# A change to a kernel

A Trainium2 kernel in Tile. Each change is traced through the code before it is run; then its result is given, and at the end why.

## The inputs

From the reference program:

~~~python
D_MODEL = 1024
BATCH = 1
SEQ = 2048
DEPTH = 1
HEAD_DIM = 128
DN_HEADS = D_MODEL // 256
DN_WIDTH = DN_HEADS * HEAD_DIM
CONV_WIDTH = 4
CHUNK = 64
SWA_GROUPS = ((128, 1), (512, 4), (2048, 16))
N_GROUPS = 3
SWA_HEADS = D_MODEL // 256
SWA_WIDTH = SWA_HEADS * HEAD_DIM
ROPE_DIM = HEAD_DIM // 4
ROPE_THETA = 500000.0
N_BRANCHES = 2
EPS = 1e-6
NEG_INF = -1e30
IN_SIZES = (3 * DN_WIDTH, DN_WIDTH, DN_HEADS, DN_HEADS,
            N_GROUPS * SWA_WIDTH, N_GROUPS * SWA_WIDTH, N_GROUPS * SWA_WIDTH, SWA_WIDTH,
            N_BRANCHES * D_MODEL)
IN_COLS = sum(IN_SIZES)
kernel_name = "hybrid_gated_deltanet_dilated_swa_block"
_drawn_inputs = setup_inputs
def setup_inputs(seed: int = 0) -> dict:
    key = jax.random.key(seed)
    ks = jax.random.split(key, 13)
    f32 = jnp.float32
    x = jax.random.normal(ks[0], (BATCH, SEQ, D_MODEL), f32)
    norm_w = 1.0 + 0.02 * jax.random.normal(ks[1], (DEPTH, D_MODEL), f32)
    w_in = jax.random.normal(ks[2], (DEPTH, D_MODEL, IN_COLS), f32) * D_MODEL ** -0.5
    conv_w = jax.random.normal(ks[3], (DEPTH, CONV_WIDTH, 1, 3 * DN_WIDTH), f32) * CONV_WIDTH ** -0.5
    dn_a_log = jnp.log(jax.random.uniform(ks[4], (DEPTH, DN_HEADS), f32, 1.0, 16.0))
    dn_dt_bias = 0.1 * jax.random.normal(ks[5], (DEPTH, DN_HEADS), f32)
    dn_norm_w = 1.0 + 0.02 * jax.random.normal(ks[6], (DEPTH, HEAD_DIM), f32)
    q_norm_w = 1.0 + 0.02 * jax.random.normal(ks[7], (DEPTH, N_GROUPS, HEAD_DIM), f32)
    k_norm_w = 1.0 + 0.02 * jax.random.normal(ks[8], (DEPTH, N_GROUPS, HEAD_DIM), f32)
    w_branch_dn = jax.random.normal(ks[9], (DEPTH, DN_WIDTH, D_MODEL), f32) * DN_WIDTH ** -0.5
    w_branch_swa = jax.random.normal(ks[10], (DEPTH, SWA_WIDTH, D_MODEL), f32) * SWA_WIDTH ** -0.5
    w_out = jax.random.normal(ks[11], (DEPTH, D_MODEL, D_MODEL), f32) * D_MODEL ** -0.5
    return {"x": x, "norm_w": norm_w, "w_in": w_in, "conv_w": conv_w, "dn_a_log": dn_a_log,
            "dn_dt_bias": dn_dt_bias, "dn_norm_w": dn_norm_w, "q_norm_w": q_norm_w, "k_norm_w": k_norm_w,
            "w_branch_dn": w_branch_dn, "w_branch_swa": w_branch_swa, "w_out": w_out}
def setup_inputs(seed=0):
    import zlib
    import numpy as np
    out = dict(_drawn_inputs(seed))
    spreads = {}
    factors = {'norm_w': 5.165,
     'dn_a_log': 3.44,
     'dn_dt_bias': 8.0,
     'dn_norm_w': 8.0,
     'q_norm_w': 8.0,
     'k_norm_w': 8.0}
    for name, (base, spread) in spreads.items():
        noise = np.random.default_rng([zlib.crc32(name.encode()), seed]).standard_normal(out[name].shape)
        drawn = base * np.exp(spread * noise) if base else spread * noise
        out[name] = __import__('jax').numpy.asarray(drawn.astype(out[name].dtype))
    for name, factor in factors.items():
        out[name] = (out[name] * factor).astype(out[name].dtype)
    return out
~~~

## The kernel

This version passes the check below. Parts that the changes do not touch are left out, as marked.

~~~python
import numpy as np
from contextlib import ExitStack
import concourse.bass as bass
from concourse import mybir
F32 = mybir.dt.float32
F32R = mybir.dt.float32r
AF = mybir.ActivationFunctionType
ALU = mybir.AluOpType
PSUM = bass.MemoryType.PSUM
P = 128
T = 2048
D = 1024
KT = D // P
NB = 4
H = 4
G = 3
# ... lines 17 to 38 left out
def dr(ap, off, dims):
    return bass.AP(tensor=ap.tensor, offset=ap.offset + off, ap=[list(d) for d in dims])
class Net:
# ... lines 42 to 46 left out
    def setup(self):
        tc, nc, ctx, i = self.tc, self.nc, self.ctx, self.i
        self.cp = cp = ctx.enter_context(tc.tile_pool(name="const", bufs=1))
        hp = ctx.enter_context(tc.tile_pool(name="hp", bufs=1))
# ... lines 51 to 69 left out
        self.qks = [[self.scratch(f"qks{h}{g}", [T, 256]) for g in range(G)] for h in range(H)]
        self.vs = [self.scratch(f"vs{g}", [T, 512]) for g in range(G)]
# ... lines 72 to 74 left out
        self.oscr = self.scratch("oscr", [T, G, H, 130])
        self.osd = self.scratch("osd", [T, H * P])
        self.mscr = self.scratch("mscr", [8, P, 8, 256])
        self.wpk = {(n, x): self.scratch(f"wpk{n}{x}", [P, 4, 512]) for n in ("T1", "T4") for x in range(2)}
    def split(self, raw, h, l, eng):
        self.nc.scalar.activation(h, raw, AF.Copy)
        eng.tensor_tensor(out=l, in0=raw, in1=h.bitcast(F32), op=ALU.subtract)
# ... lines 82 to 111 left out
    def x_chan(self, m):
        if m < 8:
            t = self.xp.tile([P, 4, 264], F32, name="xc", bufs=4)
        else:
            t = self.ap.tile([P, 4, 264], F32, name="wr", bufs=5)
# ... lines 117 to 120 left out
    def x_stat(self, m):
        nc = self.nc
        xt = self.xt.pop(m)
# ... lines 124 to 128 left out
    def x_diag(self, m):
        dg = self.dg[m] = self.up.tile([P, P], F32, name="dg", bufs=2)
        self.nc.scalar.activation(dg, self.ident, AF.Identity, scale=self.st.pop(m)[:, 1:2])
    def x_rows(self, m):
        pt = self.ps.tile([P, 512], F32, name="tp", bufs=2)
        self.nc.tensor.matmul(pt[:, :P], self.ones, self.dg.pop(m), start=True, stop=True)
# ... lines 135 to 162 left out
    def x_low(self, m, half, eng):
        op, h, l = self.xs[m][half]
        h4, l4 = (a.rearrange("p (a b) c -> p a b c", b=2) for a in (h, l))
        eng.tensor_tensor(out=l4, in0=self.x_part(m, half), in1=h4.bitcast(F32), op=ALU.subtract)
# ... lines 167 to 169 left out
    def x_sums(self, m, part):
        V = self.nc.vector
        a11, a12, a21, a22 = (self.x_part(n, half) for n in (m - 1, m) for half in range(2))
        if part == 0:
            self.xsum = {}
        def new(op, x, y, how):
            s = self.xsum[op] = self.held().bitcast(F32).rearrange("p (a b c) -> p a b c", b=2, c=P)
            V.tensor_tensor(out=s, in0=x, in1=y, op=how)
        if part == 0:
            new("S1", a21, a22, ALU.add)
            new("S2", self.xsum["S1"], a11, ALU.subtract)
        elif part == 1:
            new("S4", a12, self.xsum["S2"], ALU.subtract)
        else:
            new("S3", a11, a21, ALU.subtract)
            self.xc.pop(m - 1)
            self.xc.pop(m)
    def x_put(self, m, op):
        nc = self.nc
        s = self.xsum[op]
        j = ORDER[m] % 4
        h, l = (a[:, :, j * P:(j + 1) * P].rearrange("p (a b) c -> p a b c", b=2) for a in self.slot(op))
        nc.scalar.activation(h, s, AF.Copy)
        nc.gpsimd.tensor_tensor(out=l, in0=s, in1=h.bitcast(F32), op=ALU.subtract)
    def up_setup(self, up):
        nc = self.nc
        self.rope = up.tile([P, 16, 2, 32], F32, name="rope", bufs=1)
        self.wqk = up.tile([P, G, 2, P], F32, name="wqk", bufs=1)
        self.junk = up.tile([P, P], F32, name="junk", bufs=1)
        for j, nm in enumerate(("q_norm_w", "k_norm_w")):
            nc.sync.dma_start(self.wqk[:, :, j, :], dr(self.i[nm], 0, [[0, P], [P, G], [1, P]]))
        nc.sync.dma_start(self.rope, self.i["rope"])
    def sp_setup(self, sp):
        nc = self.nc
        self.sp = sp
        self.mask = sp.tile([P, 384], F32, name="mask", bufs=1)
        nc.sync.dma_start(self.mask, self.i["mask"])
# ... lines 207 to 212 stand in the diff
        for _ in range(count):
            self.nc.tensor.matmul(pr[:, :256], self.wz[:, 0:128], self.wz, start=True, stop=True)
    def where(self, gi):
        if gi < 4 or 60 <= gi < 64:
            return "f", gi % 60
        return (divmod(gi - 4, 7) if gi < 60 else divmod(gi - 8, 7))
    def w_load(self, u, name):
        kind, g, hs = self.seq[u][1:] if u != "f" else ("v", 2, None)
        i, c = int(name[1]) - 1, int(name[2]) - 1
        raw = self.raw[u, name] = self.ap.tile([P, 4, 264], F32, name="wr", bufs=5)
        cols = [(C_SV + g * 512 + c * 256, 256)] if kind == "v" else [(C_SQ + g * 512 + hs[c] * P, P), (C_SK + g * 512 + hs[c] * P, P)]
        if u == "f" and c == 0:
            cols.append((C_AB, 8))
        x = 0
        for col, n in cols:
            self.nc.sync.dma_start(raw[:, :, x:x + n], dr(self.i["w_in"], i * 512 * NIN + col, [[NIN, P], [P * NIN, 4], [1, n]]))
            x += n
    def w_sums(self, gi):
        u, i = self.where(gi)
        V, r = self.nc.vector, self.raw
        sub = lambda o, a, b: V.tensor_tensor(out=o[:, :, :256], in0=a[:, :, :256], in1=b[:, :, :256], op=ALU.subtract)
        if i == 1:
            r[u, "T1"] = b11 = r.pop((u, "B11"))
            sub(b11, r[u, "B12"], b11)
            t2 = r[u, "T2"] = self.ap.tile([P, 4, 264], F32, name="wr", bufs=5)
            sub(t2, r[u, "B22"], b11)
        elif i == 3:
            r[u, "T3"] = b12 = r.pop((u, "B12"))
            sub(b12, r[u, "B22"], b12)
        elif i == 5:
            r[u, "T4"] = t2 = r.pop((u, "T2"))
            sub(t2, r.pop((u, "B21")), t2)
    def w_name(self, gi):
        u, i = self.where(gi)
        return (u, FN[i]) if u == "f" else (u, PROD[i][3])
    def w_high(self, gi):
# ... lines 249 to 252 left out
    def w_low(self, gi, eng=None):
# ... lines 254 to 257 left out
        eng.tensor_tensor(out=l, in0=self.raw[u, name][:, :, :w], in1=h.bitcast(F32), op=ALU.subtract)
        if u == "f" or name in ("T1", "T3", "T4", "B22"):
            self.raw.pop((u, name))
# ... lines 261 to 266 left out
    def w_ahead(self, gi):
# ... lines 268 to 276 left out
        if u != "f" and self.seq[u][0]:
            if gi < 66:
                h, l = (self.ap.tile([P, 4, 264], F32, name="wr", bufs=5)[:, :, :256].bitcast(F32R) for _ in range(2))
# ... lines 280 to 304 left out
    def consume(self, u, tok, c, b, pr, add=None):
# ... lines 306 to 334 left out
                                               in1=self.wqk[:, g, j % 2, :], op0=ALU.mult, op1=ALU.mult)
        def turn():
            G = nc.gpsimd
            t1 = self.up.tile([P, 4, 2, 16], F32, name="t1", bufs=1)
            t2 = self.up.tile([P, 4, 2, 16], F32, name="t2", bufs=1)
            x = rec.rearrange("p a (q d) -> p (a q) d", d=P)[:, :, 0:32].rearrange("p a (b c) -> p a b c", c=16)
            rope = self.rope[:, t:t + 2].rearrange("p a q c -> p (a q) c")
            cb = rope[:, :, 0:16].unsqueeze(2).to_broadcast([P, 4, 2, 16])
            sb = rope[:, :, 16:32].unsqueeze(2).to_broadcast([P, 4, 2, 16])
            G.tensor_tensor(out=t1, in0=x, in1=cb, op=ALU.mult)
            G.tensor_tensor(out=t2, in0=x, in1=sb, op=ALU.mult)
            G.tensor_tensor(out=x[:, :, 0, :], in0=t1[:, :, 0, :], in1=t2[:, :, 1, :], op=ALU.subtract)
            G.tensor_tensor(out=x[:, :, 1, :], in0=t1[:, :, 1, :], in1=t2[:, :, 0, :], op=ALU.add)
            nc.sync.dma_start(dr(self.qks[h][g], t * P * 256, [[256, P], [P * 256, 2], [1, 256]]), rec)
        if wait:
            self.at(wait, square)
        else:
            square()
        self.at(wait + 6, scale)
        self.at(wait + 8, turn)
    def evict(self, u, i, b, pr):
        nc, hold = self.nc, self.hold
        if i == 0:
            t = hold["p1", b] = self.held().bitcast(F32)
            nc.scalar.activation(t, pr, AF.Copy)
        elif i in (1, 3):
            n = "u2" if i == 1 else "u3"
            t = hold[n, b] = self.held().bitcast(F32)
            nc.vector.tensor_tensor(out=t, in0=pr, in1=hold["p1", b], op=ALU.add)
        elif i == 2:
            self.consume(u, 0, 0, b, pr)
        else:
            n, tok, c = {4: ("u3", 1, 1), 5: ("p1", 1, 0), 6: ("u2", 0, 1)}[i]
            self.consume(u, tok, c, b, pr, hold.pop((n, b)))
    def unit(self, u):
        nc = self.nc
        if u in (1, 2, 3):
# ... lines 372 to 377 stand in the diff
            self.w_ahead(gi + 2)
            if first:
                acc[tgt] = [self.ps.tile([P, 512], F32, name="mm", bufs=4) for _ in range(2)]
            ah, al = self.slot(op)
            wh, wl = self.W.pop(gi)
            for b in range(2):
                pr = acc[tgt][b]
                for jj in range(2):
                    cs = slice((2 * b + jj) * P, (2 * b + jj + 1) * P)
                    o = pr[:, jj * 256:(jj + 1) * 256]
                    for k in range(4):
                        mm = lambda x, y, **kw: nc.tensor.matmul(o, x, y, skip_group_check=True, **kw)
                        mm(ah[:, k, cs], wh[:, k, :], start=first and jj == 0 and k == 0, stop=False)
                        mm(ah[:, k, cs], wl[:, k, :], start=False, stop=False)
                        mm(al[:, k, cs], wh[:, k, :], start=False, stop=(k == 3))
                        if k % 2:
                            self.hook()
                self.evict(u, i, b, pr)
            if nxt is None:
                if op in HOME:
                    self.restore(1 - p, HOME[op], *SLOT[op])
                if i == 6:
                    self.restore(p, "A21", *SLOT["A21"])
    def x_plan(self, base, p):
        def on(tick, fn):
            self.at(max(1, base + tick - self.tick), fn)
        def event(m):
            self.x_home(m)
            self.x_scale(m, self.x_rows(m), 0, KT)
        for idx in range(8):
            m, t = 8 * p + idx, 8 * idx
            early = t - 4 if p and idx == 1 else t
            if p:
                on(10 * idx - 96, lambda m=m, idx=idx: (self.x_stat(m), self.x_nat(m + 1) if idx < 7 else None))
                on(early - 15, lambda m=m: self.x_diag(m))
            elif idx > 1:
                on(early - 20, lambda m=m, idx=idx: (self.x_stat(m), self.x_nat(m + 1) if idx < 7 else None))
                on(early - 15, lambda m=m: self.x_diag(m))
# ... lines 416 to 421 left out
            if p or idx:
                on(early - 11, lambda m=m: event(m))
                on(early - 7, lambda m=m: (self.x_high(m, 0), self.x_high(m, 1)))
                on(early - 6, lambda m=m: (self.x_low(m, 0, self.nc.vector), self.x_low(m, 1, self.nc.gpsimd)))
# ... lines 426 to 471 left out
    def first_unit(self, p):
# ... lines 473 to 484 left out
        ws = [self.W.pop(g0 + j) for j in range(2)]
        for n, (m, half) in enumerate(parts):
            t = ORDER[m]
            if half == 0:
                prs[m] = [self.ps.tile([P, 512], F32, name="mm", bufs=4) for _ in range(2)]
            if half and len(ws) < 4:
                ws += [self.W.pop(g0 + j) for j in (2, 3)]
# ... lines 492 to 508 left out
            if half:
                pr = prs.pop(m)
                self.xs.pop(m)
# ... lines 512 to 528 left out
    def a_trans(self, a):
        nc = self.nc
        pt = self.ps.tile([P, 512], F32, name="tp", bufs=2)
# ... lines 532 to 537 left out
        else:
            h, l = (self.kq[:, j, a["slot"]::2 - a["slot"], :] for j in range(2))
            nc.scalar.activation(h, src, AF.Copy)
            self.at(1, lambda: nc.vector.tensor_tensor(out=l, in0=src, in1=h.bitcast(F32), op=ALU.subtract))
    def a_score(self, a):
        nc, sp, slot = self.nc, self.sp, a["slot"]
        lo, hi = a["span"] = (0, 256) if a["prev"] else (slot * P, slot * P + P)
        sc = self.ps.tile([P, 512], F32, name="sc", bufs=self.scb)
# ... lines 546 to 557 left out
        self.at(1, lambda: nc.scalar.activation(p[:, lo:hi], p[:, lo:hi], AF.Exp, bias=ol[:, 128:129], scale=-1.0,
                                                accum_out=ol[:, 129:130]))
    def a_ptrans(self, a):
        nc, sp, (lo, hi) = self.nc, self.sp, a["span"]
        pt = self.ps.tile([P, 512], F32, name="tp", bufs=2)
# ... lines 563 to 566 left out
    def a_pv(self, a):
        nc, g, u, slot = self.nc, a["g"], a["i"], a["slot"]
        po = self.ps.tile([P, 512], F32, name="po", bufs=1)
        if a["prev"]:
            nc.tensor.matmul(po[:, :P], a["pT"][:, P - slot * P:256 - slot * P], a["prev"]["v"], start=True, stop=False)
        nc.tensor.matmul(po[:, :P], a["pT"][:, slot * P:slot * P + P], a["v"], start=not a["prev"], stop=True)
        ol = a["ol"]
        row = G * H * 130
        off, st = ((128 * u, 1), (512 * (u % 4) + u // 4, 4), (u, 16))[g]
        def out():
            nc.vector.tensor_copy(ol[:, :P], po[:, :P])
            nc.sync.dma_start(dr(self.oscr, off * row + (g * H + a["h"]) * 130, [[st * row, P], [1, 130]]), ol)
        self.at(1, out)
    def att_add(self, h, g, items, step):
        for u, has, pre in items:
# ... lines 582 to 599 left out
    def att_step(self):
        step = self.step
        self.step += 1
        at = {step - a["at"]: a for a in self.att}
        if -3 in at:
            self.a_load(at[-3])
        for d, fn in ((1, self.a_score), (0, self.a_trans), (2, self.a_ptrans), (3, self.a_pv)):
            a = at.get(d)
# ... lines 608 to 610 left out
    def at(self, delay, fn):
        self.ev.append((self.tick + delay, len(self.ev), fn))
# ... lines 613 to 626 left out
    def c_load(self, u):
        raws = self.craw[u] = []
        for k in (0, 4):
            if u < 2:
                t = self.ap.tile([P, 4, 264], F32, name="wr", bufs=5)
# ... lines 632 to 641 left out
    def cunits(self, fns, pre, tail):
# ... lines 643 to 645 left out
        for u, n in order:
# ... lines 647 to 651 left out
            pr = self.ps.tile([P, 512], F32, name="mm", bufs=3)
# ... lines 653 to 670 left out
    def dn_setup(self, sm, dp):
        nc, i = self.nc, self.i
        self.dp = dp
        self.cw = sm.tile([P, 12, 4], F32, name="cw", bufs=1)
        for j in range(4):
            nc.sync.dma_start(self.cw[:, :, j], dr(i["conv_w"], j * 1536, [[1, P], [P, 12]]))
        self.cmask = sm.tile([P, P], F32, name="cmask", bufs=1)
        nc.sync.dma_start(self.cmask, i["cmask"])
        col = lambda n: sm.tile([P, 64], F32, name=n, bufs=1)
# ... lines 680 to 682 left out
    def ab_math(self):
        nc, i, dp = self.nc, self.i, self.dp
        with self.tc.tile_pool(name="abp", bufs=1) as ap:
            tt = lambda n, w=P: ap.tile([64, w], F32, name=n)
            B, A = tt("B"), tt("A")
            pt = self.ps.tile([P, 512], F32, name="tp", bufs=2)
# ... lines 689 to 697 left out
            nc.scalar.activation(ea, ea, AF.Exp)
# ... lines 699 to 702 left out
            nc.scalar.activation(u, u, AF.Exp, scale=-1.0)
# ... lines 704 to 720 left out
            V.tensor_tensor(out=u, in0=gc, in1=s2, op=ALU.subtract)
            V.tensor_tensor(out=e, in0=y, in1=u, op=ALU.subtract)
            V.tensor_tensor(out=u, in0=gc, in1=u, op=ALU.subtract)
            V.tensor_tensor(out=s2, in0=s2, in1=u, op=ALU.subtract)
# ... lines 725 to 729 left out
            nc.scalar.activation(B, B, AF.Exp, scale=-1.0)
# ... lines 731 to 736 left out
            nc.scalar.activation(e1, e1, AF.Exp)
            V.scalar_tensor_tensor(out=e2, in0=ng, scalar=gc[:, P - 1:P], in1=nl, op0=ALU.add, op1=ALU.add)
            nc.scalar.activation(e2, e2, AF.Exp, bias=u[:, P - 1:P])
            V.tensor_copy(e3, e1[:, 127:128].to_broadcast([64, P]))
            pt = self.ps.tile([P, 512], F32, name="tp", bufs=2)
# ... lines 742 to 773 left out
    def e_chain(self, h, period, n=0, wait=4):
# ... lines 775 to 780 left out
        def mask():
            nc.gpsimd.tensor_tensor(out=gcb[:, 1], in0=gcb[:, 1],
                                    in1=self.cmask.unsqueeze(1).to_broadcast([P, 4, P]), op=ALU.add)
        def diff():
            E = self.E[h, n] = dp.tile([P, 4, P], F32, name="E", bufs=4)
            for t in range(4):
                c = h * 16 + n * 4 + t
                nc.vector.scalar_tensor_tensor(out=E[:, t, :], in0=gcb[:, 0, t], scalar=self.ngc[:, c:c + 1],
                                               in1=gcb[:, 1, t], op0=ALU.add, op1=ALU.add)
        def expo():
            E = self.E[h, n]
            for t in range(4):
                c = h * 16 + n * 4 + t
                nc.scalar.activation(E[:, t, :], E[:, t, :], AF.Exp, bias=self.nlc[:, c:c + 1])
# ... lines 795 to 799 left out
    def k_block(self, h, n, pr):
# ... lines 801 to 807 left out
        def pe(t0):
            pt = self.ps.tile([P, 512], F32, name="tp", bufs=2)
# ... lines 810 to 818 left out
        def fin():
            cs = slice(h * 16 + n * 4, h * 16 + n * 4 + 4)
            G = nc.gpsimd
            G.tensor_scalar(out=ss[:, 0:4], in0=ss[:, 0:4], scalar1=4 * EPS, scalar2=None, op0=ALU.add)
            G.tensor_tensor(out=ss[:, 4:8], in0=ss[:, 0:4], in1=self.mhalf[:, 0:4], op=ALU.pow)
            G.tensor_tensor(out=ss[:, 8:12], in0=ss[:, 4:8], in1=self.beta[:, cs], op=ALU.mult)
            G.tensor_scalar(out=self.vss[:, cs], in0=ss[:, 8:12], scalar1=0.5, scalar2=None, op0=ALU.mult)
            G.tensor_tensor(out=ss[:, 8:12], in0=ss[:, 8:12], in1=ss[:, 4:8], op=ALU.mult)
            G.tensor_scalar(out=self.nbr[:, cs], in0=ss[:, 8:12], scalar1=-1.0, scalar2=None, op0=ALU.mult)
            G.tensor_tensor(out=self.ksn[:, cs], in0=self.nbr[:, cs], in1=self.egc[:, cs], op=ALU.mult)
# ... lines 829 to 831 left out
    def q_block(self, h, n, pr):
# ... lines 833 to 841 left out
        def prep(t0):
# ... lines 843 to 845 left out
            for j, src in enumerate((kv, qv)):
                nc.scalar.activation(kqh[:, :, j, :], src[:, t0:t0 + 2, :], AF.Copy)
                nc.gpsimd.tensor_tensor(out=kql[:, :, j, :], in0=src[:, t0:t0 + 2, :], in1=kqh[:, :, j, :].bitcast(F32),
                                        op=ALU.subtract)
        def pe(t0):
            E = self.E[h, n]
            kqh, kql = kq[t0]
            pt = self.ps.tile([P, 512], F32, name="tp", bufs=2)
            pk = self.ps.tile([P, 512], F32, name="sc", bufs=2)
# ... lines 855 to 864 left out
            nc.vector.tensor_tensor(out=la[:, t0:t0 + 2], in0=pk.rearrange("p (a b c) -> p a b c", b=2, c=P),
                                    in1=E[:, t0:t0 + 2, :].unsqueeze(2).to_broadcast([P, 2, 2, P]),
# ... lines 867 to 874 left out
        def fin():
            cs = slice(h * 16 + n * 4, h * 16 + n * 4 + 4)
            G = nc.gpsimd
            G.tensor_scalar(out=ss[:, 0:4], in0=ss[:, 0:4], scalar1=4 * EPS, scalar2=None, op0=ALU.add)
            G.tensor_tensor(out=ss[:, 4:8], in0=ss[:, 0:4], in1=self.mhalf[:, 0:4], op=ALU.pow)
            G.tensor_scalar(out=self.cq[:, cs], in0=ss[:, 4:8], scalar1=SCALE, scalar2=None, op0=ALU.mult)
# ... lines 881 to 885 left out
    def v_block(self, h, n, pr):
# ... lines 887 to 892 left out
        def pe():
            pt = self.ps.tile([P, 512], F32, name="tp", bufs=2)
            for t in range(4):
                nc.tensor.transpose(pt[:, t * P:(t + 1) * P], vT[:, t * P:(t + 1) * P], self.ident)
            for t in range(4):
                c = h * 16 + n * 4 + t
                nc.scalar.activation(vs[:, t, :], pt[:, t * P:(t + 1) * P], AF.Identity, scale=self.vss[:, c:c + 1])
            self.recput(n, h, R_VS, P, vs)
        self.at(7, pe)
    def nb_out(self):
        nc = self.nc
        pt = self.ps.tile([P, 512], F32, name="tp", bufs=2)
        nc.tensor.transpose(pt[:64, :P], self.nbr, self.ident)
        t = self.dp.tile([64, P], F32, name="nbt", bufs=1)
        nc.vector.tensor_copy(t, pt[:64, :P])
        nc.sync.dma_start(dr(self.nbscr, 0, [[P, 64], [1, P]]), t)
    def inverse(self, ip, done):
        nc = self.nc
        M = ip.tile([P, 64, 64], F32, name="M", bufs=1)
        Z = ip.tile([P, 4096], F32, name="Z", bufs=1)
        nb = ip.tile([P, 64], F32, name="nb", bufs=1)
        nc.sync.dma_start(nb, dr(self.nbscr, 0, [[64, P], [1, 64]]))
        nc.sync.dma_start(Z, dr(self.lscr, 0, [[4096, P], [1, 4096]]))
        V = nc.vector
        V.tensor_tensor(out=M, in0=Z.rearrange("p (j i) -> p i j", i=64), in1=nb.unsqueeze(2).to_broadcast([P, 64, 64]),
                        op=ALU.mult)
        V.memset(M[:, 0, :], 0.0)
        V.memset(M[:, 0, 0:1], 1.0)
        def row(i):
            if i == 64:
                nc.sync.dma_start(dr(self.vscr, 0, [[4096, P], [1, 4096]]), M.rearrange("p c i -> p (c i)"))
                zt = Z.rearrange("p (i c) -> p i c", c=64)
                for r in (slice(0, 32), slice(32, 64)):
                    V.tensor_copy(zt[:, r, :], M.rearrange("p c i -> p i c")[:, r, :])
                nc.sync.dma_start(dr(self.tscr, 0, [[4096, P], [1, 4096]]), Z)
                done()
                return
            pr = Z[:, :i * i].rearrange("p (c j) -> p c j", j=i)
            V.tensor_tensor(out=pr, in0=M[:, 0:i, 0:i], in1=M[:, i, 0:i].unsqueeze(1).to_broadcast([P, i, i]), op=ALU.mult)
# ... lines 932 to 938 stand in the diff
        nc = self.nc
        S = [qp.tile([P, P], F32, name=f"S{h}", bufs=1) for h in range(H)]
        for h in range(H):
            nc.gpsimd.memset(S[h], 0.0)
        vb = [qp.tile([P, H, P], F32, name=f"vb{j}", bufs=1) for j in range(2)]
        lo = [qp.tile([64, H, 64], F32, name=f"lo{j}", bufs=1) for j in range(2)]
        for j in range(2):
            nc.gpsimd.memset(vb[j], 0.0)
        t1 = [qp.tile([64, H, 64], F32, name=f"t1{j}", bufs=1) for j in range(2)]
        rec = {}
        def load(t):
            rec[t] = r = qp.tile([P, H, RECW], F32, name="rec", bufs=2)
            src = lambda col, w: dr(self.rec, t * P * H * RECW + col, [[H * RECW, P], [RECW, H], [1, w]])
            nc.sync.dma_start(r[:, :, 0:256], src(0, 256))
            nc.sync.dma_start(r[:, :, R_AT:RECW], src(R_AT, RECW - R_AT))
            nc.sync.dma_start(lo[t % 2],
                              dr(self.rec, t * P * H * RECW + R_LO, [[H * RECW, 64], [RECW, H], [1, 64]]))
            nc.sync.dma_start(t1[t % 2], dr(self.tscr, t * 2 * 4096, [[64, 64], [32 * 4096, H], [1, 64]]))
            for s in (0, 1):
                nc.sync.dma_start(vb[t % 2][s * 64:(s + 1) * 64, :, s * 64:(s + 1) * 64],
                                  dr(self.vscr, (t * 2 + s) * 4096, [[64, 64], [32 * 4096, H], [1, 64]]))
        def prep(t, half):
            if t == 16:
                return
            v, l = vb[t % 2], lo[t % 2]
            if half == 0:
                pz = self.ps.tile([P, 512], F32, name="sc", bufs=2)
                for h in range(H):
                    nc.tensor.matmul(pz[64:P, h * 64:h * 64 + 64], l[0:64, h, :], t1[t % 2][:, h, :], start=True, stop=True)
                z = self.zs = qp.tile([P, H, 64], F32, name="zs", bufs=1)
                nb = self.nbr.rearrange("p (h t) -> p h t", t=16)[:, :, t]
                nc.vector.tensor_tensor(out=z[64:P], in0=pz[64:P, 0:256].rearrange("p (h c) -> p h c", c=64),
                                        in1=nb[64:P].unsqueeze(2).to_broadcast([64, H, 64]), op=ALU.mult)
            else:
                pz = self.ps.tile([P, 512], F32, name="sc", bufs=2)
                for h in range(H):
                    nc.tensor.matmul(pz[0:64, h * 64:h * 64 + 64], self.zs[64:P, h, :], v[64:P, h, 64:P],
                                     start=True, stop=True)
                nc.scalar.activation(v[0:64, :, 64:P], pz[0:64, 0:256].rearrange("p (h c) -> p h c", c=64), AF.Copy)
        def stage(t, g, st, x):
            hs = (2 * g, 2 * g + 1)
            r = rec[t]
            cc = lambda a, h: a[:, h * 16 + t:h * 16 + t + 1]
            sl = lambda j, o=0: slice(o + j * P, o + j * P + P)
            if st == 0:
                p1 = self.ps.tile([P, 512], F32, name="sc", bufs=2)
                qs = x["qs"] = qp.tile([P, 256], F32, name="qs", bufs=2)
                rr = x["r"] = qp.tile([P, 256], F32, name="rr", bufs=2)
                for j, h in enumerate(hs):
                    nc.tensor.matmul(p1[:, sl(j)], r[:, h, R_KT:R_KT + P], S[h], start=True, stop=True)
                for j, h in enumerate(hs):
                    nc.tensor.matmul(p1[:, sl(j, 256)], r[:, h, R_QT:R_QT + P], S[h], start=True, stop=True)
                for j, h in enumerate(hs):
                    nc.vector.scalar_tensor_tensor(out=rr[:, sl(j)], in0=p1[:, sl(j)], scalar=cc(self.ksn, h),
                                                   in1=r[:, h, R_VS:R_VS + P], op0=ALU.mult, op1=ALU.add)
                for j, h in enumerate(hs):
                    nc.scalar.activation(qs[:, sl(j)], p1[:, sl(j, 256)], AF.Identity, scale=cc(self.egc, h))
            elif st == 1:
                p2 = x["p2"] = self.ps.tile([P, 512], F32, name="tp", bufs=2)
                for j, h in enumerate(hs):
                    nc.tensor.matmul(p2[:, sl(j)], vb[t % 2][:, h, :], x["r"][:, sl(j)], start=True, stop=True)
# ... lines 1000 to 1006 stand in the diff
                    nc.vector.scalar_tensor_tensor(out=S[h], in0=S[h], scalar=cc(self.eglb, h), in1=p4[:, sl(j)],
                                                   op0=ALU.mult, op1=ALU.add)
                for j, h in enumerate(hs):
                    nc.tensor.matmul(x["p2"][:, sl(j, 256)], r[:, h, R_AT:R_AT + P], x["vn"][:, sl(j)],
                                     start=True, stop=True)
                o = x["qs"]
                nc.vector.tensor_tensor(out=o, in0=x["p2"][:, 256:512], in1=o, op=ALU.add)
                os = qp.tile([P, 256], F32, name="os", bufs=2)
                ss = qp.tile([P, 8], F32, name="oss", bufs=2)
                for j, h in enumerate(hs):
                    nc.scalar.activation(os[:, sl(j)], o[:, sl(j)], AF.Square, accum_out=ss[:, j:j + 1])
                G = nc.gpsimd
                cqv = self.cq.rearrange("p (h t) -> p h t", t=16)[:, 2 * g:2 * g + 2, t]
                G.tensor_tensor(out=ss[:, 2:4], in0=cqv, in1=cqv, op=ALU.mult)
                G.tensor_tensor(out=ss[:, 2:4], in0=ss[:, 2:4], in1=ss[:, 0:2], op=ALU.mult)
                G.tensor_scalar(out=ss[:, 2:4], in0=ss[:, 2:4], scalar1=1.0 / P, scalar2=EPS, op0=ALU.mult, op1=ALU.add)
                G.tensor_tensor(out=ss[:, 4:6], in0=ss[:, 2:4], in1=self.mhalf[:, 0:2], op=ALU.pow)
                G.tensor_tensor(out=ss[:, 6:8], in0=ss[:, 4:6], in1=cqv, op=ALU.mult)
                for j, h in enumerate(hs):
                    nc.vector.tensor_scalar(out=os[:, sl(j)], in0=o[:, sl(j)], scalar1=ss[:, 6 + j:7 + j], scalar2=None,
                                            op0=ALU.mult)
                nc.sync.dma_start(dr(self.odn, t * P * 512 + g * 256, [[512, P], [1, 256]]), os)
        load(0)
        load(1)
        xs = {}
        def go(t, st):
            for g in (0, 1):
                stage(t, g, st, xs.setdefault((t, g), {}))
            if st:
                prep(t + 1, st - 1)
            if st == 2:
                rec.pop(t)
                if t + 2 < 16:
                    load(t + 2)
                t, st = t + 1, -1
            if t < 16:
# ... lines 1043 to 1083 left out
                   self.nc.gpsimd if (k0 and m % 2) else self.nc.vector)
    def wo_chunk(self, c):
        nc, V = self.nc, self.nc.vector
        cs = slice(c * P, (c + 1) * P)
        r = {}
        for n in FN:
            r[n] = self.rawp.tile([P, 4, P], F32, name="raw") if n[2] == "1" else self.fp.tile([P, 4, P], F32, name="raw2", bufs=3)
            off = (int(n[1]) - 1) * 512 * D + (int(n[2]) - 1) * 512 + c * P
            nc.sync.dma_start(r[n], dr(self.i["w_out"], off, [[D, P], [P * D, 4], [1, P]]))
        def put(n, raw, eng):
            self.split(raw, *(a[:, :, cs] for a in self.W[n]), eng)
        def park(n, raw, eng):
            h, l = (self.lp.tile([P, 4, P], F32R, name=x, bufs=1) for x in ("th", "tl"))
            self.split(raw, h, l, eng)
            for x, a in enumerate((h, l)):
                nc.sync.dma_start(dr(self.wpk[n, x], c * P, [[2048, P], [512, 4], [1, P]]), a.bitcast(F32))
        def sub(o, a, b):
            V.tensor_tensor(out=o, in0=a, in1=b, op=ALU.subtract)
        def first():
            put("B11", r["B11"], V)
            put("B22", r["B22"], nc.gpsimd)
        def second():
            sub(r["B11"], r["B12"], r["B11"])
            t2 = r["T2"] = self.fp.tile([P, 4, P], F32, name="raw2", bufs=3)
            sub(t2, r["B22"], r["B11"])
            sub(r["B12"], r["B22"], r["B12"])
        def fourth():
            put("B21", r["B21"], V)
            put("T3", r["B12"], nc.gpsimd)
        def fifth():
            sub(r["B21"], r["B21"], r["T2"])
            put("T2", r["T2"], V)
        for d, fn in ((9, first), (10, second), (11, lambda: park("T1", r["B11"], V)), (13, fourth), (15, fifth),
                      (17, lambda: park("T4", r["B21"], nc.gpsimd))):
            self.at(d, fn)
    def fetch(self, n):
        for x, a in enumerate(self.W[n]):
# ... lines 1121 to 1167 stand in the diff
        o = self.op.tile([P, 4, 256], F32, name="o", bufs=2).rearrange("p a c -> p (a c)")
        od, os = (o[:, x * 512:(x + 1) * 512].rearrange("p (h c) -> p h c", c=P) for x in range(2))
        for a, src in ((od, self.odn), (os, self.osd)):
            nc.sync.dma_start(a.rearrange("p h c -> p (h c)"), dr(src, t * P * 512, [[512, P], [1, 512]]))
        self.o[t] = od, os
    def o_tiles(self, nb, b):
        if nb % 2:
            return tuple(self.wp0[2 * x + b][:, :, :256] for x in range(2))
        return tuple(a[:, 4 * b:4 * b + 4, :] for a in (self.oh0, self.ol0))
    def z_load(self, t, b):
        z = self.z[t, b] = self.fp.tile([P, H, P], F32, name="z", bufs=3)
        self.nc.sync.dma_start(z, dr(self.zscr, (b * 16 + t) * P * 512, [[512, P], [P, 4], [1, P]]))
    def o_prep(self, t, b):
        nc = self.nc
        z = self.z.pop((t, b))
        pt = self.ps.tile([P, 512], F32, name="tp", bufs=2)
        for h in range(H):
            nc.tensor.transpose(pt[:, h * P:(h + 1) * P], self.o[t][b][:, h, :], self.ident)
        nc.vector.scalar_tensor_tensor(out=z, in0=pt.rearrange("p (h c) -> p h c", c=P),
                                       scalar=(0.25 if b else self.dnw), in1=z, op0=ALU.mult, op1=ALU.mult)
        hv, lv = (a[:, :, (t % 2) * P:(t % 2) * P + P] for a in self.o_tiles(t // 2, b))
        nc.scalar.activation(hv, z, AF.Copy)
        nc.gpsimd.tensor_tensor(out=lv, in0=z, in1=hv.bitcast(F32), op=ALU.subtract)
    def o_plan(self, nb, d):
        self.z = getattr(self, "z", {})
        for j, (t, b) in enumerate(((2 * nb, 0), (2 * nb, 1), (2 * nb + 1, 0), (2 * nb + 1, 1))):
            self.at(max(1, d + 3 * j - 6), lambda t=t, b=b: self.z_load(t, b))
            self.at(d + 3 * j, lambda t=t, b=b: self.o_prep(t, b))
            if b and nb < 7:
                self.at(d + 3 * j + 1, lambda t=t: self.o_load(t + 2))
    def g_load(self, i):
        if i < 64:
            nb, m = divmod(i, 8)
            gt = self.gt[i] = self.fp.tile([P, 2, 256], F32, name="gt4", bufs=7)
            self.nc.sync.dma_start(gt, dr(self.gscr, (m * 8 + nb) * P * 512, [[512, P], [256, 2], [1, 256]]))
    def fin_y(self, nb, m):
        nc = self.nc
        self.g_load(8 * nb + m + 3)
        gt = self.gt.pop(8 * nb + m)
        pr = self.ps.tile([P, 512], F32, name="mm", bufs=3)
# ... lines 1208 to 1233 left out
    def m_op(self, q):
        nc, V, ss = self.nc, self.nc.vector, self.ss
# ... lines 1236 to 1245 left out
        if i == 0:
            new("S1", part["A21"], part["A22"], ALU.add)
            new("S2", ss["S1"], part["A11"], ALU.subtract)
            if g:
                self.m_load(g + 1)
        elif i == 2:
            new("S3", part["A11"], part["A21"], ALU.subtract)
        elif i == 4:
            new("S4", part["A12"], ss["S2"], ALU.subtract)
# ... lines 1255 to 1260 left out
    def group(self, g):
        nc, V, p2 = self.nc, self.nc.vector, self.p2
# ... lines 1263 to 1270 left out
        def keep(n, pr, add=None):
            t = hold[n] = hold.get(n) or p2.tile([P, 512], F32, name="hold", bufs=5)
# ... lines 1273 to 1276 left out
        def plus(n, t, c):
            nc.gpsimd.tensor_tensor(out=hold[n], in0=hold[n], in1=xo.pop((t, c)), op=ALU.add)
# ... lines 1279 to 1285 left out
        for i, (_, tgt, first, wn) in enumerate(PROD):
            q = 7 * g + i
            self.at(1, lambda q=q: self.m_op(q + 4))
            if first:
                acc[tgt] = self.ps.tile([P, 512], F32, name="mm", bufs=3)
# ... lines 1291 to 1305 left out
            elif i == 2:
                result(0, 0, pr, xo.pop((0, 0)))
# ... lines 1308 to 1317 left out
    def run(self):
# ... lines 1319 to 1321 left out
        pool = lambda st, name, side="left": st.enter_context(tc.tile_pool(name=name, bufs=1, side=side, **tile_))
        self.setup()
        E = mybir.EngineType
        pinned = lambda sync: tc.manual_schedule(engines={E.PE, E.Activation, E.DVE, E.Pool} | ({E.SP} if sync else set()))
        sws, ast, xst, ust = ExitStack(), ExitStack(), ExitStack(), ExitStack()
        psa = ExitStack()
        self.ps = psa.enter_context(tc.tile_pool(name="psa", bufs=1, space=PSUM, **tile_))
# ... lines 1329 to 1339 left out
        w0 = self.ctx.enter_context(tc.tile_pool(name="w0", bufs=1, **tile_))
# ... lines 1341 to 1349 left out
        xst.close()
        self.up_setup(up)
        self.sp_setup(pool(sws, "sp", "right"))
        with pinned(False):
            self.att_on, self.fast = True, False
            self.at(1, self.att_loop)
            for u in range(len(self.seq)):
                if u == 6:
                    self.x_plan(self.tick + 112, 1)
                if u == 8:
                    self.first_unit(1)
                    self.fast = True
                self.unit(u)
                self.att_ready(u)
            self.att_on = False
            self.flush()
        ust.close()
        ast.close()
        psa.close()
        pst = ExitStack()
        self.ps = self.ctx.enter_context(tc.tile_pool(name="ps", bufs=2, space=PSUM, **tile_))
        self.scb = 2
        cst, bst, dst, ist, qst, fst, ost, lst, p2st = (ExitStack() for _ in range(9))
        self.rawp = self.ctx.enter_context(tc.tile_pool(name="rawp", bufs=3, **tile_))
        sm = pool(cst, "sm")
        self.gp = pool(cst, "gp")
        self.dn_setup(sm, self.gp)
        self.att_background()
        self.at(2, self.ab_math)
        pin = ExitStack()
        def open_dn():
            while self.att:
                self.hook()
            sws.close()
            self.dp = pool(dst, "dp", "right")
            pin.enter_context(pinned(False))
            self.E = {}
# ... lines 1387 to 1392 stand in the diff
        def start_scan():
            ist.close()
            self.scan(pool(qst, "qp", "right"), start_fin)
        def start_fin():
            qst.close()
            self.fin_setup(pool(ost, "op", "right"), pool(fst, "fp", "right"))
            self.o_load(0)
            self.o_load(1)
            self.o_plan(0, 10)
        pieces = [(k0, m) for m in range(8) for k0 in (0, 4)]
        pieces.reverse()
        ahead = []
        def take(n, keep=3):
            for _ in range(n):
                if pieces:
                    ahead.append(self.w_fin(*pieces.pop()))
                    if len(ahead) > keep:
                        self.w_split(*ahead.pop(0))
            while ahead and (not pieces or keep == 0):
                self.w_split(*ahead.pop(0))
        def tail():
            for j in range(8):
                self.at(j + 1, lambda j=j: take(2, 3 if j < 7 else 0))
        zu = [partial(self.z_block, j) for j in range(8)]
        gu = [partial(self.g_block, j) for j in range(16)]
        du = [partial(f, h) for h in range(H) for f in (self.k_block, self.q_block, self.v_block)]
        self.cunits(zu[:3] + du + gu[:12] + zu[3:] + gu[12:], {3: open_dn, 15: lambda: self.at(9, start_inverse)}, tail)
        self.flush()
        pin.close()
        bst.close()
        cst.close()
        self.lp = pool(lst, "lp")
        self.W["T2"] = tuple(self.lp.tile([P, 4, 512], F32R, name=n, bufs=1) for n in ("t2h", "t2l"))
        self.gt, self.mt, self.ss = {}, {}, {}
        for j in range(3):
            self.g_load(j)
        with pinned(True):
# ... lines 1430 to 1446 left out
        fst.close()
# ... lines 1448 to 1452 left out
        p2st.close()
        lst.close()
        ost.close()
# ... lines 1456 to 1488 left out
~~~

## The check

Each version is built for the chip and then run in the instruction-level simulator with its race detector on. The run must end, and the outputs must be finite and agree with the reference within bounds. A version can fail by a data race, a semaphore race, a deadlock, NaN or inf, wrong values, a read of memory that it has not written, or a refusal by the build. The simulator fills memory that was never written with NaN and refuses most reads of bytes that still belong to an earlier tile. Tile gives a tile its slot at its first write; tiles of one tag take their slots in the order in which the code first writes them, while other ready work may be reordered; a deadlock over slots is found when the kernel is built.

## Change 1, to the kernel above

~~~diff
--- before.py
+++ after.py
@@ -207,6 +207,7 @@
         self.kq = sp.tile([P, 2, 3, P], F32R, name="kq", bufs=1)
         nc.vector.memset(self.kq[:, :, 0:2, :].bitcast(F32), 0.0)
         self.aslot = 0
+        self.early = 0
         self.att = []
     def warm(self, count):
         pr = self.ps.tile([P, 512], F32, name="mm", bufs=4)
@@ -372,6 +373,12 @@
             self.at(20, lambda: self.save(0, ("A11", "A12", "A22")[u - 1]))
         p = self.seq[u][0]
         nxt = self.seq[u + 1][0] if u + 1 < len(self.seq) else None
+        if u > 8:
+            for j in range(2 if u < 11 else 3):
+                k = self.early
+                if k < 16:
+                    self.early += 1
+                    self.at(2 + 18 * j, lambda k=k: self.comb_early(k))
         acc, self.hold = {}, {}
         for i, (op, tgt, first, _) in enumerate(PROD):
             gi = 7 * u + i + (8 if p else 4)
@@ -932,7 +939,7 @@
             V.memset(M[:, i, :], 0.0)
             V.memset(M[:, i, i:i + 1], 1.0)
             V.tensor_reduce(out=M[:, 0:i, i:i + 1], in_=pr, axis=mybir.AxisListType.X, op=ALU.add)
-            self.at(max(1, round((2 * i * i / 960.0 + 0.5) / 0.95)), lambda: row(i + 1))
+            self.at(max(1, round((2 * i * i / 960.0 + 0.5) / 1.1)), lambda: row(i + 1))
         self.comb_setup(M)
         self.at(1, lambda: row(1))
     def scan(self, qp, done):
@@ -1000,7 +1007,9 @@
                 vn = x["vn"] = qp.tile([P, 256], F32, name="vn", bufs=2)
                 nc.scalar.activation(vn, p2[:, :256], AF.Copy)
             elif st == 2:
-                p4 = self.ps.tile([P, 512], F32, name="po", bufs=1)
+                if g == 0:
+                    self.p4 = self.ps.tile([P, 512], F32, name="po", bufs=1)
+                p4 = self.p4[:, g * 256:(g + 1) * 256]
                 for j, h in enumerate(hs):
                     nc.tensor.matmul(p4[:, sl(j)], r[:, h, R_KD:R_KD + P], x["vn"][:, sl(j)], start=True, stop=True)
                 for j, h in enumerate(hs):
@@ -1121,47 +1130,54 @@
             self.nc.sync.dma_start(a.bitcast(F32).rearrange("p k c -> p (k c)"), dr(self.wpk[n, x], 0, [[2048, P], [1, 2048]]))
     def comb_setup(self, M):
         self.M, self.ocs = M, {}
-        self.comb_load(0)
-        self.comb_load(1)
-        self.at(8, lambda: self.combine(0))
+        for t in (8, 9):
+            self.comb_load(t)
+        self.at(8, lambda: self.comb_next(8))
     def comb_load(self, t):
         oc = self.ocs[t] = self.cb.tile([P, G, H, 130], F32, name="oc", bufs=2)
-        if t < 2:
+        if t < 10:
             self.nc.vector.tensor_copy(oc[:, 0, 0, 0:1], self.M[:, 0, 0:1])
         self.nc.sync.dma_start(oc.rearrange("p g h c -> p (g h c)"),
                                dr(self.oscr, t * P * G * H * 130, [[G * H * 130, P], [1, G * H * 130]]))
-    def combine(self, t):
-        nc, cb, V = self.nc, self.cb, self.nc.vector
-        oc = self.ocs.pop(t)
-        if 0 < t < 15:
+    def comb_next(self, t):
+        if 8 < t < 15:
             self.comb_load(t + 1)
-        sm = cb.tile([P, 4, 12], F32, name="cs", bufs=2)
+        self.combine(t, 0, H, self.ocs.pop(t), self.cb.tile([P, 4, 12], F32, name="cs", bufs=2))
+        if t < 15:
+            self.at(10, lambda: self.comb_next(t + 1))
+    def comb_early(self, j):
+        t, h0 = j // 2, 2 * (j % 2)
+        oc = self.ap.tile([P, 4, 264], F32, name="wr", bufs=5).rearrange("p a c -> p (a c)")
+        sm = oc[:, 784:808].rearrange("p (a c) -> p a c", a=4)
+        oc = oc[:, :780].rearrange("p (g h c) -> p g h c", g=G, h=2)
+        self.nc.sync.dma_start(oc, dr(self.oscr, t * P * G * H * 130 + h0 * 130, [[G * H * 130, P], [H * 130, G], [130, 2], [1, 130]]))
+        self.at(14, lambda: self.combine(t, h0, 2, oc, sm))
+    def combine(self, t, h0, n, oc, sm):
+        nc, V = self.nc, self.nc.vector
         nm, ls = oc[:, :, :, 128], oc[:, :, :, 129]
-        mn, e, c, r = sm[:, 0, 0:4], sm[:, 1, :].rearrange("p (g h) -> p g h", h=H), \
-            sm[:, 2, :].rearrange("p (g h) -> p g h", h=H), sm[:, 3, 0:4]
+        mn, e, c, r = sm[:, 0, 0:n], sm[:, 1, :].rearrange("p (g h) -> p g h", h=n), \
+            sm[:, 2, :].rearrange("p (g h) -> p g h", h=n), sm[:, 3, 0:n]
         V.tensor_reduce(out=mn.unsqueeze(2), in_=nm.rearrange("p g h -> p h g"), axis=mybir.AxisListType.X, op=ALU.min)
-        V.tensor_tensor(out=e, in0=mn.unsqueeze(1).to_broadcast([P, G, H]), in1=nm, op=ALU.subtract)
-        nc.scalar.activation(e, e, AF.Exp)
+        V.tensor_tensor(out=e, in0=mn.unsqueeze(1).to_broadcast([P, G, n]), in1=nm, op=ALU.subtract)
         def share():
             V.tensor_tensor(out=c, in0=e, in1=ls, op=ALU.mult)
             V.tensor_reduce(out=r.unsqueeze(2), in_=c.rearrange("p g h -> p h g"), axis=mybir.AxisListType.X, op=ALU.add)
             V.reciprocal(r, r)
-            V.tensor_tensor(out=c, in0=e, in1=r.unsqueeze(1).to_broadcast([P, G, H]), op=ALU.mult)
+            V.tensor_tensor(out=c, in0=e, in1=r.unsqueeze(1).to_broadcast([P, G, n]), op=ALU.mult)
         def weigh(g):
-            V.tensor_tensor(out=oc[:, g, :, 0:P], in0=oc[:, g, :, 0:P], in1=c[:, g, :].unsqueeze(2).to_broadcast([P, H, P]),
+            V.tensor_tensor(out=oc[:, g, :, 0:P], in0=oc[:, g, :, 0:P], in1=c[:, g, :].unsqueeze(2).to_broadcast([P, n, P]),
                             op=ALU.mult)
         def add(g):
             o = oc[:, 0, :, 0:P]
             nc.gpsimd.tensor_tensor(out=o, in0=o, in1=oc[:, g, :, 0:P], op=ALU.add)
             if g == 2:
-                nc.sync.dma_start(dr(self.osd, t * P * 512, [[512, P], [P, H], [1, P]]), o)
+                nc.sync.dma_start(dr(self.osd, t * P * 512 + h0 * P, [[512, P], [P, n], [1, P]]), o)
+        self.at(1, lambda: nc.scalar.activation(e, e, AF.Exp))
         self.at(2, share)
         for g in range(G):
             self.at(3 + g, lambda g=g: weigh(g))
         for g in (1, 2):
             self.at(5 + g, lambda g=g: add(g))
-        if t < 15:
-            self.at(10, lambda: self.combine(t + 1))
     def o_load(self, t):
         nc, fp = self.nc, self.fp
         self.o = getattr(self, "o", {})
@@ -1387,6 +1403,8 @@
             self.e_chain(0, 7, wait=10)
         def start_inverse():
             self.nb_out()
+            pin.close()
+            pin.enter_context(tc.manual_schedule(engines={E.PE}))
             dst.close()
             self.cb = pool(bst, "cb")
             self.inverse(pool(ist, "ip", "right"), start_scan)
~~~

### Trace

**Step 1. The hunks.**
- `sp_setup`: new counter `self.early = 0`.
- `unit`: for `u > 8`, schedules `comb_early(k)`, two per unit at u = 9 and 10, then three, up to k = 15.
- `inverse`: divisor 0.95 becomes 1.1, so `row(i + 1)` comes fewer ticks later.
- `scan`, st == 2: one `po` PSUM tile per t, halves of 256 columns for g = 0 and 1.
- `comb_setup`, `comb_load`, `comb_next`: the late path covers only t = 8..15.
- `comb_early`: a `wr` tile, a DMA from `oscr`, then `combine` 14 ticks later on two heads.
- `combine`: head count `n`, offset `h0`; the Exp moves one tick later.
- `start_inverse`: the pin over four engines is replaced by a pin over PE.

**Step 2. `self.early`.** `sp_setup` runs before the unit loop, so the counter exists at the first use. The counts are 2 + 2 at u = 9, 10, and 3 each for u = 11..14, which makes 16. k = 0..15 gives t = 0..7 with h0 = 0 and 2. With t = 8..15 from `comb_next`, every block of `osd` has a writer.

**Step 3. Shapes in `comb_early`.** A `wr` tile has 4 × 264 = 1056 floats. 3 × 2 × 130 = 780 floats hold `oc`, and columns 784 to 808 hold `sm` as 4 × 6. In `combine`, `sm[:, 1, :]` of six columns splits into (3, 2), and `sm[:, 0, 0:2]` fits. The DRAM pattern is `[G*H*130, P], [H*130, G], [130, 2], [1, 130]`, offset `t*P*G*H*130 + h0*130`. For t = 7, h0 = 2 it ends inside `[T, G, H, 130]`. The output at `t*P*512 + h0*P` with `[P, n]` covers heads h0 and h0+1. These indices hold.

**Step 4. Who writes the `oscr` bytes that `comb_early(0)` reads?** The only printed writer is `out()` in `a_pv`, with `off, st = ((128 * u, 1), (512 * (u % 4) + u // 4, 4), (u, 16))[g]` and 128 rows of pitch `st * row`. For g = 2, item u writes tokens u, u+16, ..., u+2032. Rows 0..127 of group 2, which t = 0 reads, are therefore spread over all sixteen group-2 items: item 0 gives rows 0, 16, ..., 112, and item 15 gives rows 15, 31, ..., 127. Each item spans both halves of the sequence.

**Step 5. When can a group-2 item first run?** `gi = 7 * u + i + (8 if p else 4)` must agree with `where`, which uses `gi - 4` below 60 and `gi - 8` from 64. Hence units 0..7 have p = 0 and units from 8 have p = 1. Each pass handles eight x tiles (`m = 8 * p + idx`), 1024 tokens. The value columns of group 2 come from the "f" unit (`("v", 2, None)`), and `self.first_unit(1)` runs only when `u == 8`. The q and k columns of the other half come from p = 1 units, two heads per unit through `hs[c]`. No head's group-2 item has its full 128 rows of q, k and v before unit 8 has been traced, whatever order the omitted `seq` has. `ORDER` cannot alter this, since an item needs both halves.

**Step 6. The ticks at u = 9.** `self.att_ready(u)` follows `self.unit(u)`, so a unit-8 pair of heads can be announced only after unit 8. Unit 9 then begins and sets `comb_early(0)` at delay 2. An attention item loads at -3 in `att_step` and reaches `a_pv` at 3, six steps later, and `out` is one tick after that. There are 32 items for two heads. Even if `att_step`, whose pace is left out, ran on every tick, no item announced there could have stored a row at tick 2. Announcement earlier would not help: `consume` stores q and k through `turn` at `wait + 8`, and unit 8 has only 7 × 8 = 56 hooks for seven products, whose last product must still store afterwards.

**Step 7. Could k = 1 be better placed?** It is at tick 20 of unit 9 and reads heads 2 and 3 of t = 0. Unit 8 can carry q and k for at most two heads, so at least two of the four heads lack p = 1 group-2 data until unit 9 or later has finished. Either k = 0 or k = 1 therefore reads group-2 rows of a head whose inputs do not exist yet. This does not rest on the attention pace.

**Step 8. Does any wait repair the order?** Dependencies follow the order in which the code traces accesses. A read traced before the writes gets no wait on them; at most the later writes wait for the read. In the old code `comb_setup` ran from `inverse`, started after `open_dn` had drained `while self.att: self.hook()`. The early calls have no such guard. The DMA copies never-written DRAM, including `ol` columns 128 and 129, into `oc`; then `tensor_reduce` with min, the Exp and the weights consume it. The bytes are the simulator's NaN fill.

**Step 9. `wr` slots.** Five slots are shared. In p = 1, `w_ahead` takes `wr` for `h, l` only where `gi < 66`, so the tag looks lightly used at u = 9; the omitted lines decide the rest. Nothing printed shows a cycle.

**Step 10. `p4` in `scan`.** Stages g = 0 then 1 run in one `go`, so `self.p4` is set before g = 1 uses it. Both halves make 512 floats, one bank. The g = 1 matmul with `start=True` clears only bits, as the Trainium skill's PSUM page states, and the g = 0 sums are finished single matmuls. Vector reads and TensorE writes of one bank are serialised within the tile. This closes.

**Step 11. The rest.** Among the rows of `inverse`, the shorter `row` delays change only interleaving, because M's data edges remain. `comb_next(8)` loads 8 and 9 first, then t + 1 for t = 9..14; all loads precede their pops. The Exp at +1 comes before `share` at +2. The changed pin leaves PE in order; whether the other engines' free order meets a slot cycle is not visible.

**Step 12. Forecast.** The early combine at unit 9 reads group-2 rows of `oscr` that no instruction has yet written, on every schedule. It is expected to appear as a read of unwritten memory, with NaN as the close alternative if the fill is caught only after it is consumed. The slot and pin questions rank below it, being merely possible.

Verdict before the run: it reads memory that it has not written, or goes out of bounds (chance of passing: 7 in 100).

### Result

The version produced NaN or inf.

~~~text
NonfiniteError: oscr_215 has 33280 nan elements, 33.33333333333333%
~~~

## Trying a fix

Steps 4 to 8 found this. The message's 33280 is 128 × 2 × 130, a third of the 128 × 780 elements that one `comb_early` call loads: one whole group of two heads in `oscr`, likely group 2, not yet stored. The early path lacks a readiness test.

~~~diff
--- before.py
+++ after.py
@@ -209,4 +209,6 @@
         self.aslot = 0
         self.early = 0
+        self.comb_have = set()
+        self.comb_todo = [(t, h0) for t in range(8) for h0 in (0, 2)]
         self.att = []
     def warm(self, count):
@@ -376,8 +378,7 @@
         if u > 8:
             for j in range(2 if u < 11 else 3):
-                k = self.early
-                if k < 16:
+                if self.early < 16:
                     self.early += 1
-                    self.at(2 + 18 * j, lambda k=k: self.comb_early(k))
+                    self.at(2 + 18 * j, self.comb_early)
         acc, self.hold = {}, {}
         for i, (op, tgt, first, _) in enumerate(PROD):
@@ -584,4 +585,5 @@
             nc.vector.tensor_copy(ol[:, :P], po[:, :P])
             nc.sync.dma_start(dr(self.oscr, off * row + (g * H + a["h"]) * 130, [[st * row, P], [1, 130]]), ol)
+            self.comb_have.add((g, a["h"], u))
         self.at(1, out)
     def att_add(self, h, g, items, step):
@@ -1131,21 +1133,34 @@
     def comb_setup(self, M):
         self.M, self.ocs = M, {}
-        for t in (8, 9):
-            self.comb_load(t)
-        self.at(8, lambda: self.comb_next(8))
-    def comb_load(self, t):
-        oc = self.ocs[t] = self.cb.tile([P, G, H, 130], F32, name="oc", bufs=2)
-        if t < 10:
+        left = [(t, [h0 for x, h0 in self.comb_todo if x == t]) for t in range(8)]
+        self.comb_late = [(t, hs[0], 2 * len(hs)) for t, hs in left if hs] + [(t, 0, H) for t in range(8, 16)]
+        for q in (0, 1):
+            self.comb_load(q)
+        self.at(8, lambda: self.comb_next(0))
+    def comb_load(self, q):
+        t, h0, n = self.comb_late[q]
+        oc = self.ocs[q] = self.cb.tile([P, G, H, 130], F32, name="oc", bufs=2)
+        if q < 2:
             self.nc.vector.tensor_copy(oc[:, 0, 0, 0:1], self.M[:, 0, 0:1])
-        self.nc.sync.dma_start(oc.rearrange("p g h c -> p (g h c)"),
-                               dr(self.oscr, t * P * G * H * 130, [[G * H * 130, P], [1, G * H * 130]]))
-    def comb_next(self, t):
-        if 8 < t < 15:
-            self.comb_load(t + 1)
-        self.combine(t, 0, H, self.ocs.pop(t), self.cb.tile([P, 4, 12], F32, name="cs", bufs=2))
-        if t < 15:
-            self.at(10, lambda: self.comb_next(t + 1))
-    def comb_early(self, j):
-        t, h0 = j // 2, 2 * (j % 2)
+        self.nc.sync.dma_start(oc[:, :, 0:n, :], dr(self.oscr, t * P * G * H * 130 + h0 * 130,
+                                                    [[G * H * 130, P], [H * 130, G], [130, n], [1, 130]]))
+    def comb_next(self, q):
+        last = len(self.comb_late) - 1
+        if 0 < q < last:
+            self.comb_load(q + 1)
+        t, h0, n = self.comb_late[q]
+        sm = self.cb.tile([P, 4, 12], F32, name="cs", bufs=2)
+        self.combine(t, h0, n, self.ocs.pop(q)[:, :, 0:n, :], sm[:, :, 0:3 * n])
+        if q < last:
+            self.at(10, lambda: self.comb_next(q + 1))
+    def comb_ready(self, t, h0):
+        need = [(0, t)] + [(1, 4 * r + t // 4) for r in range(4)] + [(2, i) for i in range(16)]
+        return all((g, h, i) in self.comb_have for h in (h0, h0 + 1) for g, i in need)
+    def comb_early(self):
+        job = next((x for x in self.comb_todo if self.comb_ready(*x)), None)
+        if job is None:
+            return
+        self.comb_todo.remove(job)
+        t, h0 = job
         oc = self.ap.tile([P, 4, 264], F32, name="wr", bufs=5).rearrange("p a c -> p (a c)")
         sm = oc[:, 784:808].rearrange("p (a c) -> p a c", a=4)
~~~

An early job now starts only once its 21 attention items per head, 42 in all, have their stores traced, so its load has writers to wait for. Work missed goes to the late path, at most 16 jobs ten ticks apart, as before the change. Remaining risks are slots of `wr`, whose other users are partly left out, and a race or slot fault in the change that the early NaN hid. Chance of passing: 77 in 100.

The patched version passed the check.

The run confirms that no combine reads `oscr` before its stores are traced, and that the slots and the unchanged `p4` and pin edits pass with it. It does not show how many of the 16 early calls find a ready job, and it was not run on a chip. The patch cures the order. A call that finds none is lost, so that overlap moves to the late path, even if the job becomes ready soon after. No hunk was tested alone.

## Why change 1 failed

A read gets a wait only on writes traced before it; this comes from the order in which the code traces its accesses, not from the fill. Before the change, `open_dn` drained `self.att` before `comb_setup` issued any read of `oscr`, so all stores of `out()` stood first. `comb_early` had no such guard. A chip would be harmed (not run): whatever lay in DRAM would be weighed into `osd`.

The trace in hindsight. Steps 4 to 8 reached the cause; steps 5 to 7 decided it. Step 12's "expected to appear as a read of unwritten memory" is false as to form: the check reported NaN, which the step kept as "the close alternative", though its condition, that the fill is caught after it is consumed, does not fit: the message names the scratch `oscr` itself. Step 11's "`comb_next(8)` loads 8 and 9 first" is false: `comb_setup` loads them, and `comb_next(8)` loads nothing because `8 < t` fails; the order of loads and pops still holds. Recounted and sound: 2 + 2 + 12 = 16 calls, 780 floats per partition, 56 hooks, 32 items. The message does not say whether k = 0 or k = 1 was caught, the doubt of step 7, nor which group was missing; that it was group 2 follows from steps 4 and 5. Step 6 rested on the left-out `att_ready`, step 9 on left-out lines of `w_ahead`. Step 9's "so the tag looks lightly used at u = 9" does not follow from `gi < 66` alone: `w_load` and `w_sums` take `wr` tiles too, and `x_chan` takes them for `m` from 8.

To carry over. When a consumer of a scratch buffer is moved earlier, work out from the writers' offsets and row strides which producers write the rows it reads, and confirm that every one of them is traced before the read; strided groups can need both halves of the sequence.
